# A change to a kernel

A Trainium2 kernel in raw Bass. Each change is traced through the code before it is run; then its result is given, and at the end why.

## The inputs

From the reference program:

~~~python
D_MODEL = 1024
BATCH = 1
SEQ = 256
DEPTH = 2
DEC_BATCH = 8
DEC_SEQ = 8
PAST_LEN = 2048
PAGE_SIZE = 128
POOL_GROUPS = 4
POOL_GROUP_DIM = 128
POOL_WIDTH = POOL_GROUPS * POOL_GROUP_DIM
POOL_WINDOWS = (2, 4, 8, 16)
POOL_BUF = max(POOL_WINDOWS) - 1
POOL_OUT_GROUP = D_MODEL // POOL_GROUPS
CONV_WIDTH = 512
CONV_KERNEL = 31
CONV_BUF = CONV_KERNEL - 1
DN_HEADS = 4
DN_DK = 128
DN_DV = 128
DN_QK = DN_HEADS * DN_DK
DN_V = DN_HEADS * DN_DV
QKV_WIDTH = 2 * DN_QK + DN_V
SHORT_KERNEL = 4
SHORT_BUF = SHORT_KERNEL - 1
CHUNK = 64
N_BRANCH = 3
POOL_OFF = 0
CONV_A_OFF = POOL_OFF + POOL_WIDTH
CONV_B_OFF = CONV_A_OFF + CONV_WIDTH
QKV_OFF = CONV_B_OFF + CONV_WIDTH
Z_OFF = QKV_OFF + QKV_WIDTH
DNA_OFF = Z_OFF + DN_V
DNB_OFF = DNA_OFF + DN_HEADS
GATE_OFF = DNB_OFF + DN_HEADS
IN_COLS = GATE_OFF + N_BRANCH * D_MODEL
D_FF = 2816
N_EXPERTS = 8
TOP_K = 2
D_FF_EXPERT = 1408
N_DENSE = (DEPTH + 1) // 2
N_MOE = DEPTH // 2
DEEPNORM_ALPHA = (2 * DEPTH) ** 0.25
~~~

The reference program's inputs, by name, type and shape:

~~~text
x_prompt: float32 [1, 256, 1024]
x_sample: float32 [8, 8, 1024]
state_pool: float32 [2, 8, 15, 512]
state_conv: float32 [2, 8, 30, 512]
state_qkv_conv: float32 [2, 8, 3, 1536]
state_delta: float32 [2, 8, 4, 128, 128]
w_in: float32 [2, 1024, 6664]
w_pool: float32 [2, 4, 128, 256]
pool_scale: float32 [2, 1024]
w_dw: float32 [2, 31, 512]
b_dw: float32 [2, 512]
conv_ln_g: float32 [2, 512]
conv_ln_b: float32 [2, 512]
w_conv_out: float32 [2, 512, 1024]
w_short: float32 [2, 4, 1536]
a_log: float32 [2, 4]
dt_bias: float32 [2, 4]
dn_norm_g: float32 [2, 128]
w_dn_out: float32 [2, 512, 1024]
w_out: float32 [2, 1024, 1024]
ln1_g: float32 [2, 1024]
ln1_b: float32 [2, 1024]
ffn_wg: float32 [1, 1024, 2816]
ffn_wu: float32 [1, 1024, 2816]
ffn_wd: float32 [1, 2816, 1024]
w_router: float32 [1, 1024, 8]
b_router: float32 [1, 8]
moe_wg: float32 [1, 8, 1024, 1408]
moe_wu: float32 [1, 8, 1024, 1408]
moe_wd: float32 [1, 8, 1408, 1024]
ln2_g: float32 [2, 1024]
ln2_b: float32 [2, 1024]
~~~

## The kernel

This version passes the check below. Parts that the changes do not touch are left out, as marked.

~~~python
import numpy as np
DEPTH, D, SEQ, NSEQ, TS = 2, 1024, 256, 8, 8
T = SEQ + NSEQ * TS
KT = D // 128
H = 4
CK, SK_, PB = 31, 4, 15
CB, SB = CK - 1, SK_ - 1
FT = 11
NE = 8
CAP = 128
ALPHA = (2 * DEPTH) ** 0.25
# ... lines 12 to 18 stand in the diff
U_AB = N_QKV
U_POOL = U_AB + N_AB
U_Z = U_POOL + N_POOL
U_G = U_Z + N_Z
U_YP = U_G + N_G
U_YC = U_YP + N_YP
U_YD = U_YC + N_YC
U_WO = U_YD + N_YD
NU = U_WO + N_WO
# ... lines 28 to 35 left out
PAR = {}
# ... lines 37 to 42 left out
CON = {}
# ... lines 44 to 51 left out
def build(nc, io):
# ... lines 53 to 58 left out
    with ctx:
        base = (nc.sbuf_base + 31) // 32 * 32
        def size(shape):
            return (int(np.prod(shape[1:])) * 4 + 31) // 32 * 32
        def lay(at, *plan):
            out = []
            for name, shape, dt in plan:
                assert base + at + size(shape) <= nc.sbuf_usable_end, (name, base + at + size(shape))
                out.append(nc.alloc_sbuf_tensor_at(name, shape, dt, offset=base + at))
                at += size(shape)
            return out + [at]
# ... lines 70 to 87 left out
        (G, EXT) = lay(TOP, ("G", [128, 24, T], f32))
        (cxp, cxs, pxp, pxs, E1) = lay(EXT, ("cxp", [128, H, CB + SEQ], f32), ("cxs", [128, H, NSEQ, CB + TS], f32),
                                       ("pxp", [128, H, PB + SEQ], f32), ("pxs", [128, H, NSEQ, PB + TS], f32))
        (Ss, E2) = lay(EXT, ("Ss", [128, H, NSEQ, 128], f32))
        (qxp, qxs, qh, qT, kT, vT, Z, S, oT, tp, ts, TEMP) = lay(
            max(E1, E2), ("qxp", [128, 2, SB + SEQ], f32), ("qxs", [128, 2, NSEQ, SB + TS], f32),
            ("qh", [128, 12, NSEQ, SB], f32),
            ("qT", [128, H, T], f32), ("kT", [128, H, T], f32), ("vT", [128, H, T], f32), ("Z", [128, H, T], f32),
            ("S", [128, H, 128], f32), ("oT", [128, H, T], f32),
            ("tp", [128, 12, SB], f32), ("ts", [128, 12, NSEQ, SB], f32))
        (NT, YY, vb, kb, eg, aT, decT, dif, cacc, XX, T1, NN, kd, yb, E3) = lay(
            TEMP, *[(n, [128, H, 128], f32) for n in ("NT", "YY", "vb", "kb", "eg", "aT", "decT")],
            ("dif", [128, H, T], f32),
            ("cacc", [128, H, T], f32), *[(n, [128, H, 128], f32) for n in ("XX", "T1", "NN", "kd")],
            ("yb", [128, 2, T], f32))
# ... lines 103 to 108 stand in the diff
        (Hh, Hl, acc, gbc, sg, hf, E6) = lay(HT, ("Hh", [128, FT, T], f32r), ("Hl", [128, FT, T], f32r),
                                             ("acc", [128, KT, T], f32), ("gbc", [128, NE, T], f32),
                                             ("sg", [128, 2, T], f32), ("hf", [128, 2, T], f32))
        (gexp, _) = lay(HT, ("gexp", [128, NE, 128], f32))
# ... lines 113 to 115 left out
        (yh0, yl0, yh1, rk, rc, _) = lay(ACC + size([128, KT, T]), ("yh0", [128, D], f32r), ("yl0", [128, D], f32r),
                                         ("yh1", [128, D], f32r), ("rk", [128, 5, 3, NE], f32), ("rc", [128, 2, 3, NE, NE], f32))
        (yl1, _) = lay(SQAT, ("yl1", [128, D], f32r))
        assert size([1, D]) <= size([1, KT, NE]) + size([1, NE]) + size([1, 2, T]) + size([1, T])
        yh, yl = (yh0, yh1), (yl0, yl1)
        (sqx, _) = lay(sum(size(s) for s in ([1, NCON], [1, DEPTH, NPAR], [1, KT, T])), ("sqx", [128, KT, T], f32))
# ... lines 122 to 128 left out
        (xg, xs, _) = lay(XS + size([1, 2, KT, 2 * CAP]) + size([1, KT, 2 * CAP]), ("xg", [128, 3, D], f32), ("xs", [128, 3, D], f32))
        (xf, _) = lay(E7 - size([1, FT, CAP]) - size([1, 2, T]) - size([1, 2, 3, 2, CAP]), ("xf", [128, D], f32))
        x_tok = nc.dram_tensor("x_tok", (T + 1, D), f32).ap()
        PS = [ctx.enter_context(nc.psum_tensor(f"ps{i}", [128, 512], f32)) for i in range(8)]
        def sem(name):
            return ctx.enter_context(nc.semaphore(name))
        def C(name, rows=128):
            o, w = CON[name]
            return con[0:rows, o:o + w]
        def ones(rows=128, n=128):
            return C("ones", rows).broadcast_to([rows, n])
        def picked(i):
            o, _ = CON["pick"]
# ... lines 142 to 144 left out
        def P(l, name, i=0):
            o, _ = PAR[name]
            return par[:, l, o + i:o + i + 1]
        def over(ap, n):
            return ap.unsqueeze(1).broadcast_to([ap.shape[0], n, ap.shape[1]])
        def along(ap, n):
            return ap.unsqueeze(2).broadcast_to([ap.shape[0], ap.shape[1], n])
        xa_in, xb_in, par_in, con_in, qh_in = sem("xa_in"), sem("xb_in"), sem("par_in"), sem("con_in"), sem("qh_in")
        state_in, ss_in, out_done = sem("state_in"), sem("ss_in"), sem("out_done")
        raw_in = [sem(f"raw_in{i}") for i in range(3)]
        w_hi, w_lo, unit_done = sem("w_hi"), sem("w_lo"), sem("unit_done")
        evict_act, evict_dve = sem("evict_act"), sem("evict_dve")
        hist_zero, vch, ach = sem("hist_zero"), sem("vch"), sem("ach")
        qc_done, qt_done, qs_done, sqr_done = sem("qc_done"), sem("qt_done"), sem("qs_done"), sem("sqr_done")
# ... lines 159 to 165 stand in the diff
        csig, csilu = sem("csig"), sem("csilu")
        split_hi, split_lo = sem("split_hi"), sem("split_lo")
# ... lines 168 to 174 stand in the diff
        f_hi, f_lo, f_done = sem("f_hi"), sem("f_lo"), sem("f_done")
        f_silu, f_uev, f_dev, f_h = sem("f_silu"), sem("f_uev"), sem("f_dev"), sem("f_h")
# ... lines 177 to 194 left out
        def rows(t):
            return 128 if t < 2 else 64
# ... lines 197 to 202 left out
        def evicted(l, g):
            k = GROUPS[g]
            return (evict_act if k == "act" else evict_dve), l * GROUPS.count(k) + GROUPS[:g + 1].count(k)
        def bank_free(eng, l, g):
            n = l * len(GROUPS) + g - 4
            if n >= 0:
                eng.wait_ge(*evicted(*divmod(n, len(GROUPS))))
        def gbank(l, g):
# ... lines 211 to 231 stand in the diff
        PROD = [(t, n, e) for t in range(3) for n, e in products(t)]
        KINDS = [e for _, _, e in PROD]
# ... lines 234 to 238 left out
        def read(l, t, name):
            return consumed(number(l, t, name))
# ... lines 241 to 243 left out
        def split(l, name, i):
            return 8 + l * NSPL + SPL[name] + i + 1
# ... lines 246 to 248 left out
        def ln_at(l, w):
            return l * sum(LNT) + sum(LNT[:w])
        def shifts(l, w):
            return 16 * l + 8 * (w - 1)
        def router_next(l, w):
            return (l, w) == (DEPTH - 1, 1)
# ... lines 255 to 263 stand in the diff
            return FUNIT if i < MG + MU else D
        def m_rest(n):
# ... lines 266 to 271 left out
        STEPS = []
        def whole(u):
            return [("part", (u, p)) for p in range(4)] + [("unit", u)]
        for u in range(N_QKV):
# ... lines 276 to 278 left out
            STEPS += ([("qact", u - 1)] if u else []) + [("qconv", u)]
            STEPS += [("ab", 0)] if u == 3 else []
            STEPS += [("root", 0)] if u == 10 else []
# ... lines 282 to 288 stand in the diff
            if U_AB <= u < U_POOL and (u - U_AB) % 2:
# ... lines 290 to 300 stand in the diff
        def weight(t, n):
            return WEIGHT.get(n[0], 1.0) * (LATE if t == 2 else 1.0)
        def ready(s):
# ... lines 304 to 322 stand in the diff
        STEPS += [("osplit", H - 1)] + whole(U_YD - 1)
        for i in range(4):
            STEPS += whole(U_YD + i) + ([("mix", 2 * i - 2), ("mix", 2 * i - 1)] if i else [])
# ... lines 326 to 330 left out
        def _(sp):
# ... lines 332 to 338 left out
            def load_experts(l):
                lo, hi = e_range(l)
                with sp.Fori(lo, hi) as e:
                    for i in range(FU):
                        sp.wait_ge(f_lo, e * FU + (i + 1))
                        k = KT if i < 2 * FT else FT
                        if l == 0:
                            o = i * UNIT if i < 2 * FT else 2 * FT * UNIT + (i - 2 * FT) * FUNIT
                            src = io["w_ffn"][bass.ds(e, 1), :, o:o + k * 128].rearrange("e p n -> p (e n)")
                            dst = fraw[:, i % 5, 0:k * 128]
                        else:
# ... lines 350 to 354 left out
                            src = w[:, o:o + k * n].rearrange("p (k n) -> p k n", n=n)[:, :, 128 * c:128 * c + 128]
# ... lines 356 to 358 left out
            for l in range(DEPTH):
# ... lines 360 to 373 left out
                for b in range(2, NB):
                    load_block(l, b)
                    if b == (U_G + 20) // 2:
                        sp.wait_ge(glu_done, 4 * (l + 1))
                        sp.wait_ge(*evicted(l, U_Z))
                        sp.wait_ge(tails_done, 12 * (l + 1))
                        for dst, src in ((io["o_conv_p"][l], cxp[:, :, SEQ:]), (io["o_conv_s"][l], cxs[:, :, :, :]),
                                         (io["o_pool_p"][l], pxp[:, :, SEQ:]), (io["o_pool_s"][l], pxs[:, :, :, :]),
                                         (io["o_qkv_p"][l], tp[:, :, :]), (io["o_qkv_s"][l], ts[:, :, :, :])):
# ... lines 383 to 389 stand in the diff
                sp.wait_ge(*read(l, 1, "s1"))
                sp.dma_start(io["o_delta_p"][l], S[:, :, :]).then_inc(out_done, 16)
                for h in range(H):
                    sp.wait_ge(*read(l, 2, f"s{h}1"))
                    sp.dma_start(io["o_delta_s"][l, :, h], Ss[:, h, :, :]).then_inc(out_done, 16)
                sp.wait_ge(out_done, (l + 1) * NOUT * 16)
                sp.wait_ge(split_lo, split(l, "m", 7))
# ... lines 397 to 414 left out
        def _(pool):
# ... lines 416 to 430 left out
            def tap(l, i, k):
                if k == 0:
                    return
                n = tap_at(l, i, k)
                pool.wait_ge(tap_made, n)
                pool.wait_ge(tap_added, n - 1)
                pool.tensor_tensor(cacc[:, i, :], cacc[:, i, :], G[:, 20 + n % 4, :], ALU.add).then_inc(tap_added, 1)
# ... lines 438 to 486 left out
        def _(act):
            steps = [0]
            def link(ins):
                steps[0] += 1
                ins.then_inc(ach, 1)
                act.wait_ge(ach, steps[0])
# ... lines 493 to 542 left out
            def part(l, u, p):
# ... lines 544 to 556 left out
            def tap(l, i, k):
                n = tap_at(l, i, k)
                if k == 0:
                    act.wait_ge(glu_done, l * 4 + i + 1)
                elif n > 4:
                    act.wait_ge(tap_added, n - 4)
                w = P(l, "w_dw", CK * i + k)
                dst = cacc[:, i, :] if k == 0 else G[:, 20 + n % 4, :]
                kw = {"bias": P(l, "b_dw", i)} if k == 0 else {}
                f = ACT.Identity if k == 0 else ACT.Copy
                act.activation(dst[:, 0:SEQ], cxp[:, i, k:k + SEQ], f, scale=w, **kw)
                ins = act.activation(dst[:, SEQ:T].rearrange("p (b t) -> p b t", b=NSEQ), cxs[:, i, :, k:k + TS], f,
                                     scale=w, **kw)
                ins.then_inc(tap_made, 1)
                if k == 0:
                    act.wait_ge(tap_made, n)
                    if n > 1:
                        act.wait_ge(tap_added, n - 1)
                    act.sem_inc(tap_added, 1)
# ... lines 576 to 604 left out
            def ln(l, w):
                k, n0 = 8, ln_at(l, w)
                src = (None, X, acc)[w]
# ... lines 608 to 633 left out
            def cnorm(l, stage):
                if stage == 1:
                    for m in range(4):
                        act.wait_ge(ln_norm, ln_at(l, 0) + m + 1)
                        act.activation(cacc[:, m, :], cacc[:, m, :], ACT.Identity, scale=P(l, "cg", m), bias=P(l, "cb", m))\
                            .then_inc(caff_done, 1)
                if stage == 2:
                    for m in range(4):
                        act.wait_ge(caff_done, l * 4 + m + 1)
                        if m < 2:
                            act.activation(sq[:, m, :], cacc[:, m, :], ACT.Tanh, scale=0.5).then_inc(csig, 1)
                if stage == 3:
# ... lines 646 to 656 stand in the diff
                    act.activation(Xh[:, m, :], cacc[:, m, :], ACT.Copy, scale=0.5).then_inc(split_hi, 1)
            def delta(l, t, name):
# ... lines 659 to 673 stand in the diff
                elif name == "rs":
                    act.activation(std[0:8, :], b[0:8, 0:T], ACT.Sqrt, scale=1.0 / 128, bias=1e-6).then_inc(inc, 1)
# ... lines 676 to 691 stand in the diff
                    else:
                        act.activation(uu[:, :, 0:r], b4, ACT.Copy).then_inc(inc, 1)
                elif name == "w":
                    act.activation(wT[:, :, 0:r], b4, ACT.Copy).then_inc(inc, 1)
                elif name == "v":
                    act.activation(vn[0:r, :, :], b[0:r, :].rearrange("p (h n) -> p h n", h=H), ACT.Copy).then_inc(inc, 1)
# ... lines 698 to 720 left out
            def ffn(l):
                lo, hi = e_range(l)
# ... lines 723 to 827 left out
            for l in range(DEPTH):
                for kind, x in STEPS:
# ... lines 830 to 839 left out
                    elif kind == "ptap":
                        tap(l, *x)
# ... lines 842 to 848 stand in the diff
                        ln(l, x)
                    elif kind == "delta":
# ... lines 851 to 868 left out
        def _(pe):
            def mm3(out, wh, wl, xh, xl, start, stop):
                pe.matmul(out, wl, xh, start=start, stop=False)
                pe.matmul(out, wh, xl, start=False, stop=False)
                return pe.matmul(out, wh, xh, start=False, stop=stop)
            def part(l, u, p):
                n = l * NU + u
                g = FIRST[u]
                hi, lo = Wh[:, n % 3, :], Wl[:, n % 3, :]
                if p == 0:
                    pe.wait_ge(w_lo, n + 1)
                if u < U_YP or u >= U_WO:
                    xh, xl = (Xh, Xl) if u < U_YP else (Mh, Ml)
                    if p == 0:
                        bank_free(pe, l, g)
                    for k in (2 * p, 2 * p + 1):
                        if u == 0:
                            pe.wait_ge(split_lo, x_split(l) - KT + k + 1)
                        if u == U_WO:
                            pe.wait_ge(split_lo, split(l, "m", k))
                        c = slice(128 * k, 128 * k + 128)
                        ins = mm3(gbank(l, g)[:, 0:T], hi[:, c], lo[:, c], xh[:, k, :], xl[:, k, :], k == 0, k == KT - 1)
                elif u == U_YP:
                    for m in (2 * p, 2 * p + 1):
# ... lines 893 to 900 stand in the diff
                    return
                else:
# ... lines 903 to 906 left out
                    for k in (2 * (p % 2), 2 * (p % 2) + 1):
                        if m == 0 and u in (U_YC, U_YD):
                            pe.wait_ge(split_lo, split(l, "c" if u < U_YD else "o", k))
# ... lines 910 to 949 left out
            def delta(l, t, name):
# ... lines 951 to 992 left out
                elif name in ("kt", "vt"):
# ... lines 994 to 996 left out
                    src = kT if name == "kt" else vT
# ... lines 998 to 1002 left out
                elif name == "A":
                    pe.wait_ge(*read(l, 0, "n3"))
                    for h in heads:
                        ins = pe.matmul(out4(h, r, r), kT[:, h, cs], qT[:, h, cs], start=True, stop=True)
                elif name == "NT":
                    pe.wait_ge(*read(l, t, "G"))
                    for h in heads:
                        ins = pe.transpose(out4(h, r, r), NN[0:r, h, 0:r], C("ident", r)[:, 0:r])
# ... lines 1011 to 1022 stand in the diff
                        ins = pe.matmul(out4(h, r, r), a[0:r, h, 0:r], c[0:r, h, 0:r], start=True, stop=True)
                elif name == "u":
                    pe.wait_ge(*read(l, t, "y5" if t < 2 else "y2"))
# ... lines 1026 to 1033 left out
                elif name in ("p0", "p1"):
                    c = int(name[1])
                    pe.wait_ge(*read(l, t, "w"))
                    if (t, c) == (0, 0):
                        pe.wait_ge(s_zero, l + 1)
                    else:
                        pe.wait_ge(*(read(l, t, "s0") if c else read(l, t - 1, "s1")))
                    for h in heads:
                        ins = pe.matmul(out4(h, 128, 128), wT[:, h, :], S[:, h, :], start=True, stop=True)
# ... lines 1043 to 1048 stand in the diff
                    for h in heads:
                        ins = pe.matmul(out4(h, 128, 64), vn[q, h, :], aT[q, h, q], start=False, stop=(h == H - 1),
                                        skip_group_check=True)
# ... lines 1052 to 1055 left out
                elif name == "p":
                    pe.wait_ge(*read(l, t, "w"))
# ... lines 1058 to 1246 left out
            def ffn(l):
                lo, hi = e_range(l)
                with pe.Fori(lo, hi) as e:
                    for i in range(FU):
# ... lines 1251 to 1260 left out
                        n, xh, xl = (KT, Xh, Xl) if i < 2 * FT else (FT, Hh, Hl)
# ... lines 1262 to 1296 left out
        def _(dve):
            steps = [0]
            def step(ins):
                steps[0] += 1
                ins.then_inc(vch, 1)
                return steps[0]
            def link(ins):
                dve.wait_ge(vch, step(ins))
            def seqs(ap):
                return ap.rearrange("p (b t) -> p b t", b=NSEQ)
            def qconv(l, i):
# ... lines 1308 to 1310 left out
                last = {}
                for k in range(SK_):
                    w = P(l, "w_short", SK_ * i + k)
                    for part in (0, 1):
                        src = qxp[:, s, k:k + SEQ] if part == 0 else qxs[:, s, :, k:k + TS]
# ... lines 1316 to 1342 left out
            def ab_part(l):
                a = PAR["dt"][0]
                dve.wait_ge(ab_copied, l + 1)
                dve.tensor_tensor(tmp3[:, 0, :, :], ab[:, :, 0:4], over(par[:, l, a:a + 4], 3), ALU.add).then_inc(ab_dve, 1)
                dve.wait_ge(ab_act, 3 * l + 3)
                dve.wait_ge(ab_dve, 2 * l + 1)
# ... lines 1349 to 1352 left out
                link(dve.tensor_scalar(sc[:, 1, :, :], sc[:, 1, :, :], 0.5, 0.5, ALU.mult, ALU.add))
                dve.tensor_scalar(sc[:, 2, :, :], sc[:, 1, :, :], 0.5, None, ALU.mult).then_inc(ab_dve, 1)
# ... lines 1355 to 1402 stand in the diff
                if w == 2:
                    wrest((l + 1) * NU)
                    wrest((l + 1) * NU + 1)
                dve.wait_ge(ln_sum, 2 * l + w)
                for m in range(k):
                    if w == 1:
                        dve.wait_ge(*evicted(l, FIRST[U_WO + m]))
# ... lines 1410 to 1447 left out
            def cnorm(l, stage):
                n0 = ln_at(l, 0)
                if stage == 0:
                    dve.wait_ge(*read(l, 2, "cv"))
                    dve.wait_ge(ln_cent, n0 + 4)
                    link(dve.reciprocal(rstd[:, :], std[:, :]))
                    for m in range(4):
                        dve.tensor_tensor(cacc[:, m, :], cacc[:, m, :], rstd[:, :], ALU.mult).then_inc(ln_norm, 1)
                if stage == 3:
                    for m in range(4):
# ... lines 1458 to 1474 stand in the diff
                n4 = {"kt": 128, "vt": 128, "p0": 128, "p1": 128, "s0": 128, "s1": 128}.get(name, r)
# ... lines 1476 to 1482 stand in the diff
                def lev(s, n="lev"):
                    o = CON[n][0] + 128 * s
                    return over(con[0:r, o:o + r], H)
                if name[0] == "n":
# ... lines 1487 to 1489 left out
                    dve.scalar_tensor_tensor(out=dst, in0=dst, scalar=128 ** -0.5 if i < 4 else 1.0, in1=b[:, 0:T],
                                             op0=ALU.mult, op1=ALU.mult).then_inc(inc, 1)
# ... lines 1492 to 1494 left out
                elif name[0] == "b":
                    h = int(name[1])
                    dve.wait_ge(*read(l, 2, "o"))
                    dve.scalar_tensor_tensor(out=oT[:, h, :], in0=oT[:, h, :], scalar=P(l, "dn_g"), in1=b[:, 0:T],
                                             op0=ALU.mult, op1=ALU.mult).then_inc(inc, 1)
                elif name == "cm":
                    for m in range(4):
                        dve.wait_ge(*conved(l, m))
                        ins = dve.scalar_tensor_tensor(out=cacc[:, m, :], in0=b[:, 0:T], scalar=-1.0 / 512,
                                                       in1=cacc[:, m, :], op0=ALU.mult, op1=ALU.add)
                        if m < 3:
                            ins.then_inc(ln_cent, 1)
                    link(ins)
# ... lines 1508 to 1522 stand in the diff
                    dve.tensor_tensor(kb[0:r, :, :], b4[0:r], along(scal(6), 128), ALU.mult)
# ... lines 1524 to 1556 stand in the diff
                elif name in ("p0", "p1"):
# ... lines 1558 to 1563 stand in the diff
                        ins = dve.scalar_tensor_tensor(out=S[:, h, :], in0=S[:, h, :], scalar=gs[:, h, c:c + 1],
                                                       in1=b4[:, h, :], op0=ALU.mult, op1=ALU.add)
                    ins.then_inc(inc, 1)
                    dve.wait_ge(*read(l, t, name))
                elif name == "p":
                    dve.wait_ge(*read(l, t, "u"))
                    both = b[:, :].rearrange("p (h i a n) -> p h i a n", h=H, i=NSEQ, a=2)
                    at = [a.rearrange("p h (i n) -> p h i n", i=NSEQ) for a in (uu[:, :, 0:r], oT[:, :, cols(t)])]
# ... lines 1572 to 1604 left out
            def part(l, u, p):
# ... lines 1606 to 1643 left out
            def ffn(l):
                lo, hi = e_range(l)
# ... lines 1646 to 1711 left out
            def experts(l):
# ... lines 1713 to 1737 left out
                def add(pair, m):
# ... lines 1739 to 1804 left out
            for l in range(DEPTH):
                for kind, x in STEPS:
# ... lines 1807 to 1813 left out
                        qact(l, x)
                    elif kind == "glu":
# ... lines 1816 to 1831 stand in the diff
                        ln(l, x)
                    elif kind == "delta":
# ... lines 1834 to 1863 left out
def _constants():
# ... lines 1865 to 1879 left out
    lev = [((i >> (s + 1)) == (j >> (s + 1))) & ((i >> s) & 1 == 1) & ((j >> s) & 1 == 0) for s in range(6)]
# ... lines 1881 to 1886 left out
    put("before", np.tile((np.arange(NE)[None, :] < np.arange(NE)[:, None]).astype(np.float32).ravel(), (128, 1)))
# ... lines 1888 to 1890 left out
def kernel(**inputs):
# ... lines 1892 to 1923 left out
        for name, v in (("w_dw", _tiles(a["w_dw"][l]).transpose(0, 2, 1)), ("b_dw", _tiles(a["b_dw"][l])),
                        ("cg", _tiles(a["conv_ln_g"][l])), ("cb", _tiles(a["conv_ln_b"][l])),
                        ("w_short", _tiles(a["w_short"][l]).transpose(0, 2, 1)), ("pscale", _tiles(a["pool_scale"][l])),
                        ("dn_g", _tiles(a["dn_norm_g"][l])), ("ln1_g", _tiles(a["ln1_g"][l])), ("ln1_b", _tiles(a["ln1_b"][l])),
                        ("ln2_g", _tiles(a["ln2_g"][l])), ("ln2_b", _tiles(a["ln2_b"][l])),
                        ("a_log", np.tile(a["a_log"][l], (128, 1))), ("dt", np.tile(a["dt_bias"][l], (128, 1)))):
# ... lines 1930 to 1950 left out
    io = {k: nc.dram_tensor(k, v.shape, mybir.dt.from_np(v.dtype), kind="ExternalInput").ap() for k, v in arrays.items()}
    io |= {k: nc.dram_tensor(k, s, mybir.dt.float32, kind="ExternalOutput").ap() for k, s in outs.items()}
# ... lines 1953 to 1964 left out
~~~

## The check

Each version is built for the chip and then run in the instruction-level simulator with its race detector on. The run must end, and the outputs must be finite and agree with the reference within bounds. A version can fail by a data race, a semaphore race, a deadlock, NaN or inf, wrong values, a read of memory that it has not written, or a refusal by the build. The simulator fills memory that was never written with NaN and refuses most reads of bytes that still belong to an earlier tile. The race detector takes semaphore waits and drains, with what follows from them, as order. Queue order serves between TensorE's matmuls and transposes, except in the row-tile case below; on another engine it does not order a compute instruction's write after an earlier compute instruction's read, whatever the distance. It also counts as data races, when nothing orders them, two engines on one PSUM bank and 32-partition quadrant, reads included; two matmuls from different row tiles of one tiling mode into one bank and quadrant; and two Pool instructions in which different Q7 cores both read or both write the same 16 partitions, the cores being counted from each operand's start partition. A wait on an engine's compute instruction covers its earlier compute instructions. Most reads of SBUF or PSUM bytes last written under another tensor's name are refused, padding included.

## Change 1, to the kernel above

~~~diff
--- before.py
+++ after.py
@@ -12,7 +12,6 @@
 CHUNK = 64
 WINDOWS = (2, 4, 8, 16)
 GATE_OFF = 3592
-PTAP = 1
 UNIT = 1024
 FUNIT = FT * 128
 N_QKV, N_AB, N_POOL, N_Z, N_G, N_YP, N_YC, N_YD, N_WO = 12, 8, 4, 4, 24, 1, 4, 4, 8
@@ -103,6 +102,8 @@
         gb, dec, uu, wT, vn, tt = XX, YY, XX, T1, NN, yb
         (vblk, _) = lay(E3 - size([1, 2, T]) - 4 * size([1, H, 128]), ("vblk", [64, NSEQ, 128], f32))
         (pw, _) = lay(max(E1, E2), ("pw", [128, 2, PB + SEQ], f32))
+        (dh, _) = lay(max(E1, E2), ("dh", [128, 3, T], f32r))
+        (dl, _) = lay(TEMP + 7 * size([1, H, 128]), ("dl", [128, 3, T], f32r))
         (Mh, Ml, E5) = lay(TEMP, ("Mh", [128, KT, T], f32r), ("Ml", [128, KT, T], f32r))
         (fh, fl, fraw, HT) = lay(TOP, ("fh", [128, 3, FUNIT], f32r), ("fl", [128, 3, FUNIT], f32r),
                                  ("fraw", [128, 5, FUNIT], f32))
@@ -159,7 +160,7 @@
         ssq_done, nrm_root, nrm_inv = sem("ssq_done"), sem("nrm_root"), sem("nrm_inv")
         tails_done = sem("tails_done")
         ab_done, ab_copied, ab_act, ab_dve = sem("ab_done"), sem("ab_copied"), sem("ab_act"), sem("ab_dve")
-        glu_done, conv_dve, tap_made, tap_added, z_done, d_made = sem("glu_done"), sem("conv_dve"), sem("tap_made"), sem("tap_added"), sem("z_done"), sem("d_made")
+        glu_done, tap_made, tap_added, z_done, d_made = sem("glu_done"), sem("tap_made"), sem("tap_added"), sem("z_done"), sem("d_made")
         ln_sum, ln_cent, ln_sq, ln_sqs = sem("ln_sum"), sem("ln_cent"), sem("ln_sq"), sem("ln_sqs")
         ln_std, ln_norm, aff_done, caff_done = sem("ln_std"), sem("ln_norm"), sem("aff_done"), sem("caff_done")
         yp_seen = sem("yp_seen")
@@ -168,7 +169,7 @@
         yp_done, mix_done = sem("yp_done"), sem("mix_done")
         dmm, d_act, d_dve = sem("dmm"), sem("d_act"), sem("d_dve")
         gb_made, dif_made, kdec_made, eg_made = sem("gb_made"), sem("dif_made"), sem("kdec_made"), sem("eg_made")
-        arg_made, dec_made, xy0_made = sem("arg_made"), sem("dec_made"), sem("xy0_made")
+        arg_made, dec_made, x0_made, y0_made = sem("arg_made"), sem("dec_made"), sem("x0_made"), sem("y0_made")
         s_zero, rms_sq, rms_sum, rms_inv, o_made = sem("s_zero"), sem("rms_sq"), sem("rms_sum"), sem("rms_inv"), sem("o_made")
         vblk_made = sem("vblk_made")
         fraw_in = [sem(f"fraw_in{i}") for i in range(5)]
@@ -211,21 +212,21 @@
             return PS[(l * len(GROUPS) + g) % 4]
         def products(t):
             n = [[(f"n{i}", "dve")] if t == 0 else [] for i in range(8)]
-            out = n[4] + n[5] + [("gc", "act"), ("R", "dve")] + n[6] + n[7] + [("kt", "dve"), ("vt", "dve"), ("G", "dve"), ("NT", "act")]
+            out = [("gc", "act"), ("R", "act")] + n[4] + n[5] + n[6] + n[7]
+            out += [("kt", "dve"), ("vt", "dve")] + ([("cm", "dve")] if t == 2 else []) + [("G", "dve"), ("NT", "act")]
             if t == 2:
-                out = out[:4] + [("cm", "dve")] + out[4:] + [("cv", "act")]
+                out += [("cv", "act")]
             top = 5 if t < 2 else 2
             for s in range(1, top + 1):
                 out += [(f"t{s}", "dve")] + (n[0] if s == 1 else n[3] if s == 2 else [])
                 out += ([(f"x{s}", "dve")] if s < top else []) + (n[1] if s == 1 else [])
                 out += [(f"y{s}", "dve")] + (n[2] if s == 1 else [])
-                out += [("A", "dve")] if s == 2 else []
             if t < 2:
-                out += [("u", "act"), ("w", "act")]
+                out += [("u", "act"), ("A", "dve"), ("w", "act")]
                 for c in range(2):
                     out += [(f"p{c}", "dve"), (f"o{c}", "act"), (f"s{c}", "dve")]
             else:
-                out += [("u", "act"), ("w", "act"), ("p", "dve"), ("v", "act"), ("o", "dve")]
+                out += [("u", "act"), ("A", "dve"), ("w", "act"), ("p", "dve"), ("v", "act"), ("o", "dve")]
                 out += [("rs", "act")] + [(f"b{h}", "dve") for h in range(H)]
                 out += [(f"s{h}{b}", "dve") for h in range(H) for b in range(2)]
             return out
@@ -255,9 +256,9 @@
         def sqs_at(l, w):
             return ln_at(l, w) - l - (w > 0)
         def conved(l, i):
-            return (conv_dve, l * PTAP + i + 1) if i < PTAP else (tap_added, tap_at(l, i, CK - 1))
+            return tap_added, tap_at(l, i, CK - 1)
         def tap_at(l, i, k):
-            return (l * (4 - PTAP) + i - PTAP) * CK + k + 1
+            return (4 * l + i) * CK + k + 1
         def e_range(l):
             return (0, 2) if l == 0 else (2, 2 + NE)
         def mwidth(i):
@@ -282,7 +283,7 @@
         fill = []
         for u in range(U_AB, U_YD - 2):
             if u == U_YP:
-                fill += [("dsplit", 0), ("gap", 0), ("gap", 0)]
+                fill += [("dsplit", 3)]
             if u == U_YC:
                 fill += [("csplit", 0), ("gap", 0)]
             fill += whole(u)
@@ -290,11 +291,10 @@
                 fill += [("glu", (u - U_AB) // 2)]
         STEPS += [("qact", 11)] + fill[:8]
         fill = fill[8:]
-        taps = [("tap", (i, k)) for i in range(PTAP) for k in range(CK)]
-        for i in range(4):
-            at = (2 * i + 3) * len(taps) // 11
-            taps[at:at] = [("pool", (i, 1)), ("pool", (i, 0))]
-        ptaps = [("ptap", (i, k)) for i in range(PTAP, 4) for k in range(CK)]
+        def pool_ops(i, part):
+            return WINDOWS[i].bit_length() + (2 if part == 0 else 0)
+        pools = [("pool", (i, part, s)) for i in range(4) for part in (1, 0) for s in range(pool_ops(i, part))]
+        ptaps = [("ptap", (i, k)) for i in range(4) for k in range(CK)]
         LATE = 1.14
         WEIGHT = {"t": 1.93, "x": 0.08, "y": 1.51, "u": 0.88, "w": 0.72, "p": 0.42,
                   "k": 1.18, "v": 1.42, "A": 0.07, "n": 0.38, "s": 1.08}
@@ -304,19 +304,26 @@
             if s[0] == "pool":
                 return ("unit", U_POOL + s[1][0]) in STEPS
             return s[1][1] > 0 or ("glu", s[1][0]) in STEPS
+        PRODUCTS = [((t, n), e) for t, n, e in PROD]
         CHAIN = [(t, n) for t, n, _ in PROD if n != "rs" and not (t == 2 and n[0] in "bs")]
         total, done = sum(weight(t, n) for t, n in CHAIN), 0.0
         early = sum(weight(t, n) for t, n in CHAIN if t < 2)
-        queues = [(fill, len(fill), 0.0, total), (taps, len(taps), 5.0, early), (ptaps, len(ptaps), 6, early)]
+        queues = [(fill, len(fill), 0.0, total), (pools, len(pools), 14.0, early), (ptaps, len(ptaps), 5, early)]
         for t, n in CHAIN:
             STEPS += [("delta", (t, n))]
+            if t == 2 and n in ("gc", "R", "kt"):
+                STEPS += [("dsplit", ("gc", "R", "kt").index(n))]
             if t == 2 and n in ("cv", "t1", "y1", "t2"):
                 STEPS += [("cnorm", ("cv", "t1", "y1", "t2").index(n))]
             done += weight(t, n)
+            act_next = CHAIN.index((t, n)) + 1 < len(CHAIN) and dict(PRODUCTS)[CHAIN[CHAIN.index((t, n)) + 1]] == "act"
             for todo, count, lo, hi in queues:
+                if todo is ptaps and act_next:
+                    continue
                 while todo and count - len(todo) < count * (done - lo) / (hi - lo) and (todo is fill or ready(todo[0])):
                     STEPS += [todo.pop(0)]
-        assert not fill and not taps and not ptaps
+        assert not fill and not pools and not ptaps
+        assert STEPS.index(("pool", (3, 0, 5))) < STEPS.index(("dsplit", 0)) < STEPS.index(("dsplit", 2)) < STEPS.index(("dsplit", 3))
         STEPS += [("delta", (2, "rs"))] + whole(U_YD - 2)
         for i in range(H):
             STEPS += [("delta", (2, f"b{i}")), ("rms", i)] + ([("osplit", i - 1)] if i else [])
@@ -383,7 +390,6 @@
                             sp.dma_start(dst, src).then_inc(out_done, 16)
                     if b == (U_YP + 2) // 2:
                         sp.wait_ge(d_made, 8 * (l + 1))
-                        sp.wait_ge(*conved(l, PTAP - 1))
                         sp.wait_ge(*conved(l, 3))
                         sp.wait_ge(out_done, (l * NOUT + 6) * 16)
                         sp.dma_start(Ss[:, :, :, :], io["st_delta"][l]).then_inc(ss_in, 16)
@@ -646,11 +652,11 @@
                     for m in (2, 3):
                         act.wait_ge(csilu, l * 4 + m - 1)
                         act.activation(sq[:, m % 2, :], cacc[:, m, :], ACT.Tanh, scale=0.5).then_inc(csig, 1)
-            def dsplit(l):
-                act.wait_ge(unit_done, l * NU + U_YP)
-                for i in range(4):
-                    act.wait_ge(d_made, l * 8 + 2 * i + 2)
-                    act.activation(Xh[:, 4 + i, :], dif[:, i, :], ACT.Copy).then_inc(split_hi, 1)
+            def dsplit(l, i):
+                if i == 3:
+                    act.wait_ge(unit_done, l * NU + U_YP)
+                act.wait_ge(d_made, 8 * (l + 1) if i < 3 else l * 8 + 2 * i + 2)
+                act.activation(dh[:, i, :] if i < 3 else Xh[:, 7, :], dif[:, i, :], ACT.Copy).then_inc(split_hi, 1)
             def csplit(l):
                 for m in range(4):
                     act.wait_ge(csilu, l * 4 + m + 1)
@@ -659,15 +665,13 @@
                 j, r = number(l, t, name), rows(t)
                 b = dbank(j)
                 b4 = b[:, 0:4 * r].rearrange("p (h n) -> p h n", h=H)
-                if dict(products(t)).get(name) == "act" or name == "R":
+                if dict(products(t)).get(name) == "act":
                     act.wait_ge(dmm, j + 1)
                 inc = consumed(j)[0]
                 if name == "cm":
                     act.wait_ge(z_done, 4 * (l + 1))
-                    for m in range(4):
+                    for m in (0, 1):
                         act.wait_ge(ln_cent, ln_at(l, 0) + m + 1)
-                        if m >= 2:
-                            act.wait_ge(ln_sqs, sqs_at(l, 0) + m - 1)
                         act.activation(sq[:, m % 2, :], cacc[:, m, :], ACT.Square).then_inc(ln_sq, 1)
                 elif name == "cv":
                     act.activation(std[:, :], b[:, 0:T], ACT.Sqrt, scale=1.0 / 512, bias=1e-5).then_inc(inc, 1)
@@ -676,16 +680,22 @@
                 elif name == "gc":
                     act.activation(sc[0:r, 3:5, t, :], b[0:r, 0:8].rearrange("p (a h) -> p a h", a=2), ACT.Copy)
                     act.activation(sc[0:r, 5, t, :], b[0:r, 0:4], ACT.Exp)
+                    if t:
+                        act.wait_ge(*read(l, t - 1, "s1"))
                     act.activation(gs[:, :, :], b[:, 16:48].rearrange("p (h n) -> p h n", h=H), ACT.Exp).then_inc(inc, 1)
                     act.wait_ge(dif_made, l * 3 + t + 1)
                     act.activation(sc[0:r, 7, t, :], sc[0:r, 7, t, :], ACT.Exp).then_inc(kdec_made, 1)
                 elif name == "R":
-                    act.activation(eg[:, :, 0:r], b4, ACT.Exp).then_inc(eg_made, 1)
                     act.wait_ge(arg_made, l * 3 + t + 1)
-                    act.activation(dec[0:r, :, 0:r], dec[0:r, :, 0:r], ACT.Exp, scale=-1.0)
-                    act.activation(decT[0:r, :, 0:r], decT[0:r, :, 0:r], ACT.Exp).then_inc(dec_made, 1)
+                    act.activation(dec[0:r, :, 0:r], dec[0:r, :, 0:r], ACT.Exp, scale=-1.0).then_inc(dec_made, 1)
+                    act.activation(eg[:, :, 0:r], b4, ACT.Exp).then_inc(inc, 1)
+                    act.activation(decT[0:r, :, 0:r], decT[0:r, :, 0:r], ACT.Exp).then_inc(eg_made, 1)
                 elif name == "NT":
                     act.activation(NT[0:r, :, 0:r], b4[0:r], ACT.Copy).then_inc(inc, 1)
+                    for m in (2, 3) if t == 2 else ():
+                        act.wait_ge(ln_cent, ln_at(l, 0) + m + 1)
+                        act.wait_ge(ln_sqs, sqs_at(l, 0) + m - 1)
+                        act.activation(sq[:, m % 2, :], cacc[:, m, :], ACT.Square).then_inc(ln_sq, 1)
                 elif name == "u":
                     if t < 2:
                         act.activation(uu[:, :, :], b4, ACT.Copy).then_inc(inc, 1)
@@ -842,7 +852,7 @@
                     elif kind == "cnorm":
                         cnorm(l, x)
                     elif kind == "dsplit":
-                        dsplit(l)
+                        dsplit(l, x)
                     elif kind == "csplit":
                         csplit(l)
                     elif kind == "ln":
@@ -893,8 +903,8 @@
                         pe.wait_ge(split_lo, split(l, "d", m // 2))
                         bank_free(pe, l, g + m)
                         c = slice(128 * m, 128 * m + 128)
-                        mm3(gbank(l, g + m)[:, 0:T], hi[:, c], lo[:, c], Xh[:, 4 + m // 2, :], Xl[:, 4 + m // 2, :],
-                            True, True).then_inc(yp_seen, 1)
+                        xh, xl = (dh[:, p, :], dl[:, p, :]) if p < 3 else (Xh[:, 7, :], Xl[:, 7, :])
+                        mm3(gbank(l, g + m)[:, 0:T], hi[:, c], lo[:, c], xh, xl, True, True).then_inc(yp_seen, 1)
                     if p == 3:
                         pe.wait_ge(yp_seen, (l + 1) * 8)
                         pe.sem_inc(unit_done, 1)
@@ -1011,12 +1021,15 @@
                 elif name[0] == "t" :
                     s = int(name[1])
                     if s == 1:
-                        pe.wait_ge(xy0_made, l * 3 + t + 1)
+                        pe.wait_ge(x0_made, l * 3 + t + 1)
+                        pe.wait_ge(*read(l, t, "NT"))
                     else:
                         pe.wait_ge(*read(l, t, f"x{s - 1}"))
                     for h in heads:
                         ins = pe.matmul(out4(h, r, r), NT[0:r, h, 0:r], XX[0:r, h, 0:r], start=True, stop=True)
                 elif name[0] in "xy":
+                    if name[1] == "1":
+                        pe.wait_ge(y0_made, l * 3 + t + 1)
                     pe.wait_ge(*read(l, t, "t" + name[1]))
                     for h in heads:
                         a, c = (YY, T1) if name[0] == "x" else (T1, YY)
@@ -1043,6 +1056,7 @@
                 elif name in ("o0", "o1"):
                     c = int(name[1])
                     q = slice(64 * c, 64 * c + 64)
+                    pe.wait_ge(*read(l, t, "A"))
                     for h in heads:
                         pe.matmul(out4(h, 128, 64), S[:, h, :], eg[:, h, q], start=(h == 0), stop=False, skip_group_check=True)
                     pe.wait_ge(*read(l, t, f"p{c}"))
@@ -1355,48 +1369,38 @@
             def root(l):
                 dve.wait_ge(nrm_root, l + 1)
                 dve.reciprocal(rstd[0:8, :], std[0:8, :]).then_inc(nrm_inv, 1)
-            def pool(l, i, part):
-                w = WINDOWS[i]
-                dve.wait_ge(*evicted(l, U_POOL + i))
-                d = dif[:, i, :]
+            summed = [0]
+            def pool(l, i, part, s):
+                w, n = WINDOWS[i], PB + (SEQ if part == 0 else TS)
+                d, levels = dif[:, i, :], WINDOWS[i].bit_length() - 1
                 src = pxp[:, i, :] if part == 0 else pxs[:, i, :, :]
-                n = PB + (SEQ if part == 0 else TS)
                 def at(ap, a, b):
                     return ap[:, a:b] if part == 0 else ap[:, :, a:b]
                 bufs = [pw[:, q, :] if part == 0 else pw[:, q, 0:NSEQ * n].rearrange("p (b t) -> p b t", b=NSEQ)
                         for q in (0, 1)]
-                cur, step_, q = src, 1, 0
-                while step_ < w:
-                    lo = 2 * step_ - 1
-                    link(dve.tensor_tensor(at(bufs[q], lo, n), at(cur, lo, n), at(cur, lo - step_, n - step_), ALU.add))
-                    cur, step_, q = bufs[q], 2 * step_, 1 - q
-                out = d[:, 0:SEQ] if part == 0 else seqs(d[:, SEQ:T])
-                ins = dve.scalar_tensor_tensor(out=out, in0=at(cur, PB, n), scalar=1.0 / w, in1=at(src, PB, n),
-                                               op0=ALU.mult, op1=ALU.subtract)
-                if part == 0:
-                    link(ins)
+                whole_sum, spare = bufs[(levels - 1) % 2], pw[:, levels % 2, 0:16]
+                if s == 0:
+                    dve.wait_ge(*evicted(l, U_POOL + i))
+                    if l or i or part == 0:
+                        dve.wait_ge(d_made, l * 8 + 2 * i + (part == 0))
+                else:
+                    dve.wait_ge(vch, summed[0])
+                if s < levels:
+                    lo, cur = 2 ** (s + 1) - 1, bufs[(s - 1) % 2] if s else src
+                    ins = dve.tensor_tensor(at(bufs[s % 2], lo, n), at(cur, lo, n), at(cur, lo - 2 ** s, n - 2 ** s), ALU.add)
+                elif s == levels:
+                    out = d[:, 0:SEQ] if part == 0 else seqs(d[:, SEQ:T])
+                    ins = dve.scalar_tensor_tensor(out=out, in0=at(whole_sum, PB, n), scalar=1.0 / w, in1=at(src, PB, n),
+                                                   op0=ALU.mult, op1=ALU.subtract)
+                elif s == levels + 1:
                     o = CON["invcnt"][0] + 16 * i
-                    link(dve.tensor_tensor(pw[:, q, 0:16], cur[:, PB:PB + 16], con[:, o:o + 16], ALU.mult))
-                    ins = dve.tensor_tensor(d[:, 0:16], pw[:, q, 0:16], src[:, PB:PB + 16], ALU.subtract)
-                ins.then_inc(d_made, 1)
-                dve.wait_ge(d_made, l * 8 + 2 * i + (2 if part == 0 else 1))
-            last = {}
-            def tap(l, i, k):
-                w = P(l, "w_dw", CK * i + k)
-                for part in (0, 1):
-                    src = cxp[:, i, k:k + SEQ] if part == 0 else cxs[:, i, :, k:k + TS]
-                    out = cacc[:, i, 0:SEQ] if part == 0 else seqs(cacc[:, i, SEQ:T])
-                    if k == 0:
-                        if part == 0:
-                            dve.wait_ge(glu_done, l * 4 + i + 1)
-                        ins = dve.tensor_scalar(out, src, w, P(l, "b_dw", i), ALU.mult, ALU.add)
-                    else:
-                        dve.wait_ge(vch, last[part])
-                        ins = dve.scalar_tensor_tensor(out=out, in0=src, scalar=w, in1=out, op0=ALU.mult, op1=ALU.add)
-                    if k == CK - 1 and part:
-                        ins.then_inc(conv_dve, 1)
-                    else:
-                        last[part] = step(ins)
+                    ins = dve.tensor_tensor(spare, whole_sum[:, PB:PB + 16], con[:, o:o + 16], ALU.mult)
+                else:
+                    ins = dve.tensor_tensor(d[:, 0:16], spare, src[:, PB:PB + 16], ALU.subtract)
+                if s == pool_ops(i, part) - 1:
+                    ins.then_inc(d_made, 1)
+                else:
+                    summed[0] = step(ins)
             def ln(l, w):
                 k, n0 = 8, ln_at(l, w)
                 src = (None, X, acc)[w]
@@ -1458,17 +1462,22 @@
                         dve.wait_ge(csig, l * 4 + m + 1)
                         dve.scalar_tensor_tensor(out=cacc[:, m, :], in0=sq[:, m % 2, :], scalar=1.0, in1=cacc[:, m, :],
                                                  op0=ALU.add, op1=ALU.mult).then_inc(csilu, 1)
-            def dsplit(l):
-                for i in range(4):
-                    dve.wait_ge(split_hi, split(l, "d", i))
-                    dve.tensor_tensor(Xl[:, 4 + i, :], dif[:, i, :], Xh[:, 4 + i, :].bitcast(f32), ALU.subtract)\
-                        .then_inc(split_lo, 1)
+            def dsplit(l, i):
+                dve.wait_ge(split_hi, split(l, "d", i))
+                lo, hi = (dl[:, i, :], dh[:, i, :]) if i < 3 else (Xl[:, 7, :], Xh[:, 7, :])
+                dve.tensor_tensor(lo, dif[:, i, :], hi.bitcast(f32), ALU.subtract).then_inc(split_lo, 1)
             def csplit(l):
                 for m in range(4):
                     dve.wait_ge(split_hi, split(l, "c", m))
                     dve.scalar_tensor_tensor(out=Xl[:, m, :], in0=cacc[:, m, :], scalar=0.5,
                                              in1=Xh[:, m, :].bitcast(f32), op0=ALU.mult, op1=ALU.subtract)\
                         .then_inc(split_lo, 1)
+            def decays_along(l, t):
+                r = rows(t)
+                dve.wait_ge(ab_dve, 2 * l + 2)
+                if t:
+                    dve.wait_ge(*read(l, t - 1, "p1"))
+                dve.tensor_copy(gb[0:r, :, :], along(sc[0:r, 0, t, :], 128)).then_inc(gb_made, 1)
             def delta(l, t, name):
                 j, r = number(l, t, name), rows(t)
                 b = dbank(j)
@@ -1476,7 +1485,7 @@
                 b4 = b[:, 0:4 * n4].rearrange("p (h n) -> p h n", h=H)
                 p = "s" if t == 2 else "p"
                 inc = consumed(j)[0]
-                if dict(products(t))[name] == "dve":
+                if dict(products(t))[name] == "dve" and name != "A":
                     dve.wait_ge(dmm, j + 1)
                 def scal(i):
                     return sc[0:r, i, t, :]
@@ -1508,15 +1517,13 @@
                     dve.sem_inc(ln_cent, 1)
                     dve.sem_inc(inc, 1)
                 elif name == "gc":
-                    dve.wait_ge(ab_dve, 2 * l + 2)
-                    dve.tensor_copy(gb[0:r, :, :], along(scal(0), 128)).then_inc(gb_made, 1)
                     dve.wait_ge(*read(l, t, "gc"))
                     dve.tensor_tensor(scal(7), scal(4), scal(3), ALU.subtract).then_inc(dif_made, 1)
                     link(dve.tensor_tensor(scal(6), scal(1), scal(5), ALU.mult))
                 elif name == "R":
-                    dve.wait_ge(eg_made, l * 3 + t + 1)
+                    dve.wait_ge(dmm, j + 1)
                     link(dve.tensor_tensor(decT[0:r, :, 0:r], b4[0:r], along(scal(3), r), ALU.subtract))
-                    dve.tensor_scalar(dec[0:r, :, 0:r], decT[0:r, :, 0:r], 0.0, None, ALU.max).then_inc(inc, 1)
+                    dve.tensor_scalar(dec[0:r, :, 0:r], decT[0:r, :, 0:r], 0.0, None, ALU.max)
                     dve.tensor_scalar(decT[0:r, :, 0:r], decT[0:r, :, 0:r], 0.0, None, ALU.min).then_inc(arg_made, 1)
                 elif name == "kt":
                     dve.wait_ge(kdec_made, l * 3 + t + 1)
@@ -1524,33 +1531,36 @@
                     dve.tensor_tensor(kd[0:r, :, :], b4[0:r], along(scal(7), 128), ALU.mult).then_inc(inc, 1)
                 elif name == "vt":
                     dve.tensor_tensor(vb[0:r, :, :], b4[0:r], along(scal(2), 128), ALU.mult).then_inc(inc, 1)
-                elif name == "G":
                     dve.wait_ge(dec_made, l * 3 + t + 1)
                     link(dve.scalar_tensor_tensor(out=dec[0:r, :, 0:r], in0=dec[0:r, :, 0:r], scalar=-1.0,
                                                   in1=over(C("strict_" + p, r), H), op0=ALU.mult, op1=ALU.mult))
                     link(dve.tensor_tensor(dec[0:r, :, 0:r], dec[0:r, :, 0:r], along(scal(1), r), ALU.mult))
+                elif name == "G":
                     dve.tensor_tensor(NN[0:r, :, 0:r], b4[0:r], dec[0:r, :, 0:r], ALU.mult).then_inc(inc, 1)
+                    dve.wait_ge(*read(l, t, "G"))
+                    link(dve.tensor_tensor(XX[0:r, :, 0:r], NN[0:r, :, 0:r], lev(0), ALU.mult))
+                    dve.tensor_tensor(XX[0:r, :, 0:r], XX[0:r, :, 0:r], over(C("ident", r)[:, 0:r], H), ALU.add)\
+                        .then_inc(x0_made, 1)
                 elif name == "A":
+                    dve.wait_ge(eg_made, l * 3 + t + 1)
                     link(dve.tensor_tensor(decT[0:r, :, 0:r], decT[0:r, :, 0:r], over(C("cum_" + p, r), H), ALU.mult))
                     dve.wait_ge(*read(l, 0, "n3"))
                     dst = eg[:, :, :] if t < 2 else wT[:, :, 64:128]
                     dve.tensor_tensor(dst, qT[:, :, cols(t)], eg[:, :, 0:r], ALU.mult)
+                    dve.wait_ge(dmm, j + 1)
                     dve.tensor_tensor(aT[0:r, :, 0:r], b4[0:r], decT[0:r, :, 0:r], ALU.mult).then_inc(inc, 1)
                 elif name == "NT":
-                    dve.wait_ge(*read(l, t, "G"))
-                    link(dve.tensor_tensor(XX[0:r, :, 0:r], NN[0:r, :, 0:r], lev(0), ALU.mult))
-                    link(dve.tensor_tensor(XX[0:r, :, 0:r], XX[0:r, :, 0:r], over(C("ident", r)[:, 0:r], H), ALU.add))
                     dve.wait_ge(*read(l, t, "NT"))
                     link(dve.tensor_tensor(YY[0:r, :, 0:r], NT[0:r, :, 0:r], lev(0, "lev0t"), ALU.mult))
                     dve.tensor_tensor(YY[0:r, :, 0:r], YY[0:r, :, 0:r], over(C("ident", r)[:, 0:r], H), ALU.add)\
-                        .then_inc(xy0_made, 1)
+                        .then_inc(y0_made, 1)
                 elif name[0] == "t":
                     dve.tensor_tensor(T1[0:r, :, 0:r], b4[0:r], lev(int(name[1])), ALU.mult).then_inc(inc, 1)
                 elif name[0] in "xy":
                     m = XX if name[0] == "x" else YY
                     s = int(name[1])
                     if s == 1:
-                        dve.wait_ge(xy0_made, l * 3 + t + 1)
+                        dve.wait_ge(x0_made if name[0] == "x" else y0_made, l * 3 + t + 1)
                     elif name[0] == "y":
                         dve.wait_ge(*read(l, t, f"y{s - 1}"))
                     dve.tensor_tensor(m[0:r, :, 0:r], m[0:r, :, 0:r], b4[0:r], ALU.add).then_inc(inc, 1)
@@ -1558,6 +1568,8 @@
                     q = slice(64 * int(name[1]), 64 * int(name[1]) + 64)
                     dve.wait_ge(*read(l, t, "u"))
                     dve.tensor_tensor(vn[q, :, :], uu[q, :, :], b4[q], ALU.subtract).then_inc(inc, 1)
+                elif name == "o1":
+                    decays_along(l, t + 1)
                 elif name in ("s0", "s1"):
                     c = int(name[1])
                     for h in range(H):
@@ -1816,16 +1828,15 @@
                         glu(l, x)
                     elif (kind, x) == ("ab", 1):
                         ab_part(l)
+                        decays_along(l, 0)
                     elif kind == "root":
                         root(l)
                     elif kind == "pool":
                         pool(l, *x)
-                    elif kind == "tap":
-                        tap(l, *x)
                     elif kind == "cnorm":
                         cnorm(l, x)
                     elif kind == "dsplit":
-                        dsplit(l)
+                        dsplit(l, x)
                     elif kind == "csplit":
                         csplit(l)
                     elif kind == "ln":
~~~

### Trace

1. The diff by hunk.
- PTAP goes. New `dh` lies over `qxp`/`qxs`/`qh`, and `dl` at TEMP+7 tiles.
- `conv_dve` goes; `xy0_made` splits into `x0_made` and `y0_made`.
- `products`: `gc`,`R` first, `R` becomes "act", `cm` before `G`, `A` after `u`. All taps now run on ACT and Pool.
- STEPS: pools become single ops, taps are skipped before ACT products, dsplit splits into four.
- ACT: `dsplit`, the `cm` squares, the `gs` wait, `R`, `NT`. PE: U_YP operands, the `t1`/`x1`/`y1` waits, the `o0`/`o1` wait.
- DVE: `pool`, `dsplit`, `decays_along`, `R`, `vt`, `G`, `A`, `NT`, `o1`.

2. Space of `dh`. 3·320·4 = 3840 bytes. `qxp` takes 2080 after rounding, `qxs` 704, `qh` 1152: 3936 together. `dh` ends before `qT`. It reaches `qh`, which `pw` (2168 bytes) did not. Could the next `qh` load collide? SP reaches the next layer only after `sp.wait_ge(split_lo, split(l, "m", 7))`, far behind U_YP. The issue line is left out, but the printed wait precedes it.

3. `dh` against `pw`. ACT waits `d_made` at 8(l+1) for i<3, the last increment of the last pool op, so every `pw` read has ended. Closed.

4. `dl`. Seven tiles of 2048 = 14336, exactly where `dif` starts. `dl[:, i]` therefore covers `dif[:, i]` for i = 0..2. Is `dif` read after being renamed? DVE reads `dif[:, i]` and writes `dl[:, i]` elementwise over the same bytes; ACT's read of it is finished by `split_hi`. `dif[:, 3]` is outside (3840 of 5120) and is the only one read later. The next layer writes all of `dif` at s == levels before reading. Both tensors are f32r like `Xh`/`Xl`, and the f32 view uses `bitcast`.

5. Pool ops. Window 16: levels 4, part 0 has 5+2 = 7 ops, s = 0..6: four sums, the scale, the count product, the last subtract. Part 1 has 5, s = 0..4. Window 2: levels 1, part 0 has s = 0..3. Level s reads from lo-2^s = 2^s-1, the previous lo, so no unwritten element. Each s>0 waits `vch` at the previous op; writing `bufs[0]` at s=2 follows s=1's completed read. s=0 waits `d_made` at l·8+2i+(part==0): for (0,0) 1, for (3,0) 7, for l=1 (0,1) 8, each the count of finished parts. For (0,1) at l=0, earlier DVE reads of `qxp` are covered by the `link` waits in `gc` and `R`, since the queue starts at weight 14.

6. The builder asserts. Weights: t=0 is about 33.8, t=1 30.8, so early is 64.6 and total about 87.5. By (1,s1), where the pool queue's ratio is 1, all pools have popped, before dsplit 0 at (2,gc). The assert names op 5, while op 6 is last, but that pops too. Taps are held at (1,s1) since `gc` is act, and at (2,gc) since `R` is act; at (2,R) `kt` is dve, so the remainder pops, ahead of `cm`. dsplit 3 is about fill item 204, at weight near 80, after dsplit 2 at kt.

7. Taps and G slots 20..23. U_G+20 begins near fill item 184; at (2,R) about 172 are placed, so its eviction follows the taps. Slot reuse: tap n waits `tap_added` n-4. At l=1, i=0, k=0, n = 125 and ACT waits 124 before its `sem_inc`. SP's Ss load waits `conved(l, 3)`, 124 at l=0, after every tap's read of `cxp`. `cacc[:, 0]` is now written by ACT behind `glu_done`.

8. `R`. DVE waits `dmm`, reads the bank, writes `dec`, `decT`, and posts `arg_made`. ACT waits it before touching the bank with the `eg` exp, whose increment releases the bank. No two engines share it, and PE's reuse follows both reads. `dec_made` precedes DVE's use in `vt`; `eg_made` sits on the last ACT exp, and `A` waits it. The in-place min keeps its neighbour, the max that reads the same `decT`, in the same order as in the version that passes.

9. `gb`. It aliases XX and `uu`. `decays_along(l, t+1)` at `o1` waits `read(p1)`; the p1 subtract was the last read of `uu`. PE's reads of XX ended before `u`. For t=0 it follows `ab_part` and waits `ab_dve` 2l+2. Does anything still use XX then? The printed lines show no conv scratch there; the left-out lines decide, and none printed conflicts. Whether the DVE loop dispatches `o1` is left out, but act products `gc` and `NT` already reach its `delta`.

10. `gs` and `eg`. ACT waits `read(t-1, "s1")` before overwriting `gs`, covering DVE's scalar reads. `eg` is written later on ACT; PE's `o1` read finished before `s1`. Closed.

11. X and Y seeds. `G` writes NN, waits it, builds XX with a link, posts `x0_made`; PE finished reading `gb` before `R` was consumed. YY (=`dec`) is written after `read(G)`. PE `t1` waits x0 and NT; `x1`,`y1` wait `y0_made` because they read YY. DVE waits match.

12. `A`. For t<2, `eg` is multiplied in place, then `aT`; PE `o0` now waits `read(A)` before its `eg` matmuls. The DVE `dmm` wait is kept immediately before the bank read. For t=2 it writes `wT[:, :, 64:128]`, outside T1's 0:64 columns. PE `p` needs it; its wait is left out. Before the change `A` also lay behind no printed wait of `p`, with bank reuse reaching only `y2`, and waits are taken by name, so the reorder does not loosen it. `v` and `o` follow `p`, whose `d_dve` count exceeds A's.

13. Deadlock over squares. ACT `cm` needs only `ln_cent` 1, 2. ACT `NT` copies first, then waits `ln_sqs`, which PE can post in `cv`, since NT is issued before it and consumed already. `cv`'s bank, four back, belongs to `vt`. No cycle.

14. U_YP. Part p uses m = 2p, 2p+1, so m//2 = p matches `dh[:, p]`, and part 3 uses Xh 7. `split_lo` is awaited each time. ACT takes Xh 7 only after `unit_done` U_YP. Later Ml writes over `dl` lie behind this unit's evictions.

15. Weighing. No fault was found. The riskiest accesses are the early `gb` write over XX, closed by `read(l, t - 1, "p1")`, and `dl` over `dif`, closed by `split_hi`. Residual risk sits in left-out lines: the scratch use near `ab` and the waits of `p`. The forecast is that the version runs to the end with right values.

Verdict before the run: it passes the check (chance of passing: 77 in 100).

### Result

The version passed the check. It also gave the right result on a Trainium2 chip.

## Why change 1 passed

A near version failed with a data race:

~~~text
RaceCondition: Single-core race (core 0)
WRITE(dh_106) without proper synchronization with prior op READ(pxs_77) that updates out_done to 64, but this WRITE only waited on out_done >= 0. The prior op is SDMA packets on HWDGE queue of SP (qSPDynamicHW) engines 0,1,2,3,4,5,6,7,8,9,10,11,12,13,14,15 (#38 on engine 0).
Prior Instruction I-208 :  SP DMACopy out=[dt.float32@o_pool_s_set:[[736, 128], [1, 736]]] in=[dt.float32@pxs_77_set:[[736, 128], [1, 736]]] queue=qSPDynamicHW mode=Copy oob_is_err=True cce_op=AluOpType.bypass single_packet=False ant_dge_precooked=True  update:S[out_done]+=16
[cut]
~~~

From that version to this one:

~~~diff
--- before.py
+++ after.py
@@ -103,5 +103,5 @@
         (vblk, _) = lay(E3 - size([1, 2, T]) - 4 * size([1, H, 128]), ("vblk", [64, NSEQ, 128], f32))
         (pw, _) = lay(max(E1, E2), ("pw", [128, 2, PB + SEQ], f32))
-        (dh, _) = lay(E2, ("dh", [128, 3, T], f32r))
+        (dh, _) = lay(max(E1, E2), ("dh", [128, 3, T], f32r))
         (dl, _) = lay(TEMP + 7 * size([1, H, 128]), ("dl", [128, 3, T], f32r))
         (Mh, Ml, E5) = lay(TEMP, ("Mh", [128, KT, T], f32r), ("Ml", [128, KT, T], f32r))
@@ -671,8 +671,6 @@
                 if name == "cm":
                     act.wait_ge(z_done, 4 * (l + 1))
-                    for m in range(4):
+                    for m in (0, 1):
                         act.wait_ge(ln_cent, ln_at(l, 0) + m + 1)
-                        if m >= 2:
-                            act.wait_ge(ln_sqs, sqs_at(l, 0) + m - 1)
                         act.activation(sq[:, m % 2, :], cacc[:, m, :], ACT.Square).then_inc(ln_sq, 1)
                 elif name == "cv":
@@ -695,4 +693,8 @@
                 elif name == "NT":
                     act.activation(NT[0:r, :, 0:r], b4[0:r], ACT.Copy).then_inc(inc, 1)
+                    for m in (2, 3) if t == 2 else ():
+                        act.wait_ge(ln_cent, ln_at(l, 0) + m + 1)
+                        act.wait_ge(ln_sqs, sqs_at(l, 0) + m - 1)
+                        act.activation(sq[:, m % 2, :], cacc[:, m, :], ACT.Square).then_inc(ln_sq, 1)
                 elif name == "u":
                     if t < 2:
~~~

The easiest place to break is the start of `dh`. EXT holds `cxp` 4576, `cxs` 4864, `pxp` 4352 (4336 rounded up to a multiple of 32 by `size`) and `pxs` 2944 bytes per partition, so E1 is EXT + 16736. `Ss` takes 16384, so E2 is 352 bytes lower.

In the near version `("dh", [128, 3, T], f32r)` lay at E2, on the last 352 bytes of `pxs`. SP's fourth output copy, `(io["o_pool_s"][l], pxs[:, :, :, :])`, reads those bytes and raises `out_done` to 64. ACT's `dsplit` writes `dh` after `d_made`, with no wait on `out_done`; the message says exactly this: WRITE(dh_106) against READ(pxs_77), "only waited on out_done >= 0".

`lay(max(E1, E2), ...)` moves the start to E1. The 3840 bytes then cover `qxp`, `qxs` and `qh` (2080 + 704 + 1152 = 3936) and end before `qT`. The printed output copies read none of those three: the qkv tails leave from `tp` and `ts`.

The deciding rule is in the check and the message: a compute instruction's write over bytes that an SP DMA reads needs a semaphore path from the DMA's read. The Trainium skill's DMA page agrees that the ordering an author has is the completion semaphore. Disjoint bytes remove the need.

The trace in hindsight. The outcome was right, but the deciding place was only half tested. Step 2 summed the upper end of `dh` and the next `qh` load; step 3 checked `pw`. Neither compared its lower end with `pxs` and the output copy, which is where the near version failed.

False: step 13, "ACT `cm` needs only `ln_cent` 1, 2": it first waits `z_done` at 4(l+1), and the counts are `ln_at(l, 0)` + 1 and + 2.

Step 8 closed the max/min pair on `decT` by likeness to the passing version. Steps 9, 12 and 13 rested on left-out lines: scratch near `ab`, the waits of `p`, `dbank` and PE's square sums. The pass settles these for the simulator's run; the chip run shows only a right result.

To carry over. When a new buffer is laid over the place where alternative layouts end, work out both ends in bytes and check each overlapped tensor for an output DMA still reading it, with the writer's wait on that DMA's semaphore.
